# A change to a kernel

A Trainium2 kernel in raw Bass. Each change is traced through the code before it is run; then its result is given, and at the end why.

## The inputs

From the reference program:

~~~python
D_MODEL = 1024
BATCH = 1
SEQ = 256
DEPTH = 1
CHUNK = 64
N_ATTN_HEADS = 8
HEAD_DIM = 64
ATTN_WIDTH = N_ATTN_HEADS * HEAD_DIM
CONV_GROUPS = 8
CONV_WIDTH_CH = 512
CONV_K = 3
Q_BLOCK = 128
FFN_HIDDEN = int(math.ceil(8 * D_MODEL / 3 / 256) * 256)
RMS_EPS = 1e-6
_COLS = [ATTN_WIDTH, ATTN_WIDTH, ATTN_WIDTH, N_ATTN_HEADS,
         CONV_WIDTH_CH, CONV_WIDTH_CH, CONV_WIDTH_CH,
         D_MODEL, D_MODEL]
IN_COLS = sum(_COLS)
_SPLITS = list(np.cumsum(_COLS)[:-1])
MEM_LEN = 256
RET_HEADS = 4
RET_HEAD_DIM = 128
RET_WIDTH = RET_HEADS * RET_HEAD_DIM
DIFF_HEADS = 4
DIFF_HALF_DIM = 64
DIFF_V_DIM = 2 * DIFF_HALF_DIM
DIFF_WIDTH = DIFF_HEADS * DIFF_V_DIM
MIX_WIDTH = RET_WIDTH + DIFF_WIDTH
IN_COLS_2 = 4 * RET_WIDTH + 3 * DIFF_WIDTH
MEM_HEADS = 4
MEM_HEAD_DIM = D_MODEL // MEM_HEADS
D_FF = 2816
CHUNK_2 = 128
EPS = 1e-6
NEG_BIG = -1e30
_drawn_inputs = setup_inputs
def setup_inputs(seed=0):
    out = dict(first_inputs(seed))
    for name, value in second_inputs(seed + 1).items():
        if name != "x":
            out[name + "_2"] = value
    return out
def setup_inputs(seed=0):
    import zlib
    import numpy as np
    out = dict(_drawn_inputs(seed))
    spreads = {}
    factors = {'norm_ffn1_2': 8.0,
     'norm_mix_2': 4.164,
     'ret_norm_2': 8.0,
     'diff_q_norm_2': 8.0,
     'diff_k_norm_2': 8.0,
     'diff_norm_2': 64.0,
     'norm_mem_q_2': 8.0,
     'norm_mem_kv_2': 8.0,
     'mem_q_norm_2': 8.0,
     'mem_k_norm_2': 8.0,
     'norm_ffn2_2': 26.08,
     'norm_out_2': 8.384}
    for name, (base, spread) in spreads.items():
        noise = np.random.default_rng([zlib.crc32(name.encode()), seed]).standard_normal(out[name].shape)
        drawn = base * np.exp(spread * noise) if base else spread * noise
        out[name] = __import__('jax').numpy.asarray(drawn.astype(out[name].dtype))
    for name, factor in factors.items():
        out[name] = (out[name] * factor).astype(out[name].dtype)
    return out
~~~

## The kernel

This version passes the check below. Parts that the changes do not touch are left out, as marked.

~~~python
from contextlib import ExitStack
import concourse.bass as bass
from concourse import mybir
F32 = mybir.dt.float32
F32R = mybir.dt.float32r
ALU = mybir.AluOpType
ACT = mybir.ActivationFunctionType
AX = mybir.AxisListType.X
P = 128
T = 256
D = 1024
KD = D // P
HID = 2816
PAIRS = HID // (2 * P)
CH = 2048
RING = 3
EPS = 1e-6
LAM_INIT = 0.2
Q, K, V, GB, GC, HC, GATE_C, GATE_A = 0, 2, 4, 6, 8, 10, 12, 16
BR0, BR1, OUT1, MEMK = 20, 22, 24, 28
FFN = [32, 69, 128]
MEMV = 65
DQ, DK, RV, RQ, RK, DV, RG = 102, 104, 106, 108, 110, 112, 114
OUT2, MEMQ, OUTM = 116, 120, 124
CHUNKS = 161
FFN_CHUNKS = 3 * PAIRS
def upnum(c):
    n = c if c < BR0 else c - 4
    for b in FFN:
        if c >= b + FFN_CHUNKS:
            n -= PAIRS
    return n
UP_FFN = [28, 54, 102]
assert all(upnum(b) == u for b, u in zip(FFN, UP_FFN))
A_TOKX, A_F, A_LOGF, A_CUM = 0, 1, 2, 3
A_KMEM = [4, 5, 7, 8]
A_TOKM = 6
A_DIFF = [9, 11, 12, 13]
A_TOK2 = 10
A_MEAN = [14, 15]
A_VAR = [16, 17]
A_DOUT = [18, 19]
A_QMEM = [20, 21, 22, 23]
H_KMEM, H_DIFF, H_VAR, H_DOUT, H_QMEM = 0, 4, 8, 10, 12
G_MIX_PRE, G_MIX_POST, G_FFN_PRE, G_FFN_POST = 0, 8, 16, 24
G_FFN1, G_MIX2, G_MEMQ, G_MEMKV, G_FFN2, G_OUT = 32, 40, 48, 56, 64, 72
CONV, RETN, DIFN, MQN, MKN, DQN, DKN, LAMQ, LAMK, BF = 80, 92, 93, 94, 96, 98, 99, 100, 101, 102
C_ID, C_ONE, C_BD, C_TRI, C_CAUSAL, C_END = 0, 128, 256, 384, 640, 896
def build(nc, a, out):
    with ExitStack() as ctx:
        def sb(name, shape, dt=F32):
            return ctx.enter_context(nc.sbuf_tensor(name, shape, dt))
        def sem(name):
            return ctx.enter_context(nc.semaphore(name))
        stage = sb("stage", [P, RING, CH])
        w_hi = sb("w_hi", [P, RING, CH], F32R)
        w_lo = sb("w_lo", [P, RING, CH], F32R)
        x_T = sb("x_T", [P, KD, T])
        act_hi = sb("act_hi", [P, KD, T], F32R)
        act_lo = sb("act_lo", [P, KD, T], F32R)
# ... lines 61 to 71 left out
        tok_mem = sb("tok_mem", [P, 2])
        sq_acc = sb("sq_acc", [P, 2, T])
        sq_tmp = sb("sq_tmp", [P, 2, T])
        h_sq = sb("h_sq", [P, 2, T])
        h_std = sb("h_std", [P, 2, T])
        q_pad = sb("q_pad", [P, 2, 4, T])
        k_T = sb("k_T", [P, 4, T])
# ... lines 79 to 120 left out
        ident = const[:, C_ID:C_ID + P]
        ones = const[:, C_ONE:C_ONE + P]
        halves = const[:, C_BD:C_BD + P]
        tri = const[:, C_TRI:C_TRI + T]
# ... lines 125 to 130 left out
        bank = [ctx.enter_context(nc.psum_tensor(f"bank{i}", [P, 512], F32)) for i in range(8)]
        pair = [b[:, :].rearrange("p (a t) -> p a t", a=2) for b in bank]
        quad = [b[:, :].rearrange("p (a t) -> p a t", a=4) for b in bank]
        UP, SUM, AUX, ACC = 0, 2, 3, 4
# ... lines 135 to 139 left out
        zeroed, par_turned, par_ready = sem("zeroed"), sem("par_turned"), sem("par_ready")
        x_turned, x_done = sem("x_turned"), sem("x_done")
        act_hi_done, act_lo_done = sem("act_hi_done"), sem("act_lo_done")
        sq_done, sum_done, std_done, rs_done = sem("sq_done"), sem("sum_done"), sem("std_done"), sem("rs_done")
        aux_done, aux_free = sem("aux_done"), sem("aux_free")
        hsq_done, hn_done = sem("hsq_done"), sem("hn_done")
        wf_hi_done, wf_lo_done = sem("wf_hi_done"), sem("wf_lo_done")
        fz_done, fexp_done, fln_done = sem("fz_done"), sem("fexp_done"), sem("fln_done")
# ... lines 148 to 166 left out
        def store(engine, t, j):
            cols = slice(512 * j, 512 * j + 512)
            engine.dma_start(out[0, P * t:P * t + P, cols], natural[:, t, cols]).then_inc(stored, 16)
        @block.sync
        def _(sp):
            def slot(c):
                return c % RING
            def free(c):
                if isinstance(c, int) and c < RING:
                    return
                sp.wait_ge(lo_done, c - RING + 1)
            def whole(c, w, col, place):
                free(c)
                sp.dma_start(stage[:, place, :].rearrange("p (k n) -> p k n", k=KD),
                             w.rearrange("(k p) n -> p k n", p=P)[:, :, bass.ds(col, 2 * P)]
                             ).then_inc(landed[place], 16)
            def rows(c, w, r, n, col, width, place):
                free(c)
                sp.dma_start(stage[:, place, :].rearrange("p (k n) -> p k n", k=n),
                             w[bass.ds(r, n * P), col:col + width].rearrange("(k p) n -> p k n", p=P)
                             ).then_inc(landed[place], 16)
            def wholes(c, w, col, n):
                for i in range(n):
                    whole(c + i, w, col + 256 * i, slot(c + i))
            def feed_forward(base, w_g, g_col, w_u, u_col, w_d):
                whole(base, w_g, g_col, slot(base))
                whole(base + 1, w_u, u_col, slot(base + 1))
                with sp.Fori(0, PAIRS - 2) as t:
                    c = base + 2 + t * 3
                    whole(c, w_g, t * 256 + (g_col + 256), slot(base + 2))
                    rows(c + 1, w_d, t * 256, 2, 0, D, slot(base + 3))
                    whole(c + 2, w_u, t * 256 + (u_col + 256), slot(base + 4))
                last = base + FFN_CHUNKS - 1
                whole(last - 3, w_g, (PAIRS - 1) * 256 + g_col, slot(last - 3))
                whole(last - 2, w_u, (PAIRS - 1) * 256 + u_col, slot(last - 2))
                for i in range(2):
                    rows(last - 1 + i, w_d, (PAIRS - 2 + i) * 256, 2, 0, D, slot(last - 1 + i))
            sp.dma_start(natural, a["x"][0].rearrange("(t p) d -> p t d", p=P)).then_inc(x_landed, 16)
            wholes(Q, w_in, 0, 6)
            wholes(GB, w_in, 1544, 14)
            for i in range(4):
                rows(BR0 + i, a["w_branch"][0, i // 2], 0, 4, 512 * (i % 2), 512, slot(BR0 + i))
            wholes(OUT1, a["w_out"][0], 0, 4)
            wholes(MEMK, a["mem_w_kv_2"][0], 0, 4)
            feed_forward(FFN[0], a["w_gate_up"][0], 0, a["w_gate_up"][0], HID, a["w_down"][0])
            wholes(MEMV, a["mem_w_kv_2"][0], D, 4)
            feed_forward(FFN[1], a["ffn1_w1_2"][0], 0, a["ffn1_w3_2"][0], 0, a["ffn1_w2_2"][0])
            for c, col in ((DQ, 2048), (DK, 2560), (RV, 1024), (RQ, 0), (RK, 512), (DV, 3072), (RG, 1536)):
                wholes(c, w_in2, col, 2)
            wholes(OUT2, a["w_out_2"][0], 0, 4)
            wholes(MEMQ, a["mem_w_q_2"][0], 0, 4)
            wholes(OUTM, a["mem_w_o_2"][0], 0, 4)
            feed_forward(FFN[2], a["ffn2_w1_2"][0], 0, a["ffn2_w3_2"][0], 0, a["ffn2_w2_2"][0])
            for j in range(2):
                sp.wait_ge(nat_done[0], j + 1)
                store(sp, 0, j)
            sp.wait_ge(stored, 64)
        @block.tensor
        def _(pe):
            def three(dst, w, lo_w, x, lo_x, first, last, group=True):
                pe.matmul(dst, w, x, start=first, stop=False, skip_group_check=not group)
                pe.matmul(dst, w, lo_x, start=False, stop=False, skip_group_check=not group)
                return pe.matmul(dst, lo_w, x, start=False, stop=last, skip_group_check=not group)
            def up_bank(c, u):
                pe.wait_ge(lo_done, c + 1)
                if not isinstance(u, int) or u >= 2:
                    pe.wait_ge(up_free, u - 1)
            def up(c, hi, lo, ready=None, base=0, u=None, place=None, bank_no=None):
                u = upnum(c) if u is None else u
                place = c % RING if place is None else place
                dst = pair[UP + (u % 2 if bank_no is None else bank_no)]
                up_bank(c, u)
                wh = w_hi[:, place, :].rearrange("p (k n) -> p k n", k=KD)
# ... lines 240 to 247 left out
            def up_tok(c, hi, lo):
                u, place = upnum(c), c % RING
                up_bank(c, u)
                wh = w_hi[:, place, :].rearrange("p (k n) -> p k n", k=KD)
                wl = w_lo[:, place, :].rearrange("p (k n) -> p k n", k=KD)
                for t in range(2):
                    for k in range(KD):
                        xs = slice(t * P, t * P + P)
                        mm = three(pair[UP + u % 2][:, t, :], hi[:, k, xs], lo[:, k, xs],
                                   wh[:, k, :], wl[:, k, :], k == 0, k == KD - 1)
                mm.then_inc(used, 1)
            def sums(n):
                pe.wait_ge(sq_done, n + 1)
                if n:
                    pe.wait_ge(std_done, n)
                pe.matmul(bank[SUM][:, 0:T], ones, sq_acc[:, 0, :], start=True, stop=False)
                pe.matmul(bank[SUM][:, 0:T], ones, sq_acc[:, 1, :], start=False, stop=True).then_inc(sum_done, 1)
            def aux(n):
                if n:
                    pe.wait_ge(aux_free, n)
            def turn_rs(n, which, norm):
                pe.wait_ge(rs_done, norm + 1)
                aux(n)
                pe.transpose(bank[AUX][:, 0:P], which[:, 0:P], ident)
                pe.transpose(bank[AUX][:, P:2 * P], which[:, P:T], ident).then_inc(aux_done, 1)
            def head_norm(n, j, mat, both):
                pe.wait_ge(hsq_done, j + 1)
                aux(n)
                if both:
                    pe.matmul(bank[AUX][:, 0:T], mat, h_sq[:, 0, :], start=True, stop=False)
                    mm = pe.matmul(bank[AUX][:, 0:T], mat, h_sq[:, 1, :], start=False, stop=True)
                else:
                    mm = pe.matmul(bank[AUX][:, :], mat, h_sq[:, :, :], start=True, stop=True)
                mm.then_inc(aux_done, 1)
            def logits(g, first, bias):
                qt, b = g // 4, g % 4
                nk = P * (qt + 1)
                if qt:
                    pe.wait_ge(lg_free, first + g - 3)
                for par_ in range(2):
                    dst = pair[ACC + b][:, par_, 0:nk]
                    mm = pe.matmul(dst, q_pad[:, par_, b, qt * P:qt * P + P], k_T[:, b, 0:nk],
                                   start=True, stop=not bias)
                    if bias:
                        mm = pe.matmul(dst, sel[:, 2 * b + par_, :], negc[:, 0:nk], start=False, stop=True)
                mm.then_inc(lg_done, 1)
            def ffn_chunk(c, base, f, i, first, place):
# ... lines 295 to 298 left out
                last = first == "last"
                hid_hi, hid_lo = (act_hi, act_lo) if last else (ffn_hi, ffn_lo)
                for m in range(KD):
                    for k in range(2):
# ... lines 303 to 309 left out
            def feed_forward(f, prep, norm, extra=None):
                base, u0 = FFN[f], UP_FFN[f]
                up(base, act_hi, act_lo, act_lo_done, 8 * prep)
                if extra is not None:
                    extra()
                sums(norm)
                up(base + 1, act_hi, act_lo)
                s = [(base + 2 + j) % RING for j in range(3)]
                def body(t, first):
                    c = base + 2 + t * 3
                    up(c, act_hi, act_lo, u=u0 + 2 + t * 2, place=s[0], bank_no=0)
                    ffn_chunk(c + 1, base, f, t, first, s[1])
                    up(c + 2, act_hi, act_lo, u=u0 + 3 + t * 2, place=s[2], bank_no=1)
                body(0, "first")
                with pe.Fori(1, PAIRS - 2) as t:
                    body(t, "")
                t = PAIRS - 2
                c = base + 2 + t * 3
                up(c, act_hi, act_lo, u=u0 + 2 + t * 2, bank_no=0)
                up(c + 1, act_hi, act_lo, u=u0 + 3 + t * 2, bank_no=1)
                ffn_chunk(c + 2, base, f, t, "", (c + 2) % RING)
                ffn_chunk(base + FFN_CHUNKS - 1, base, f, PAIRS - 1, "last", (base + FFN_CHUNKS - 1) % RING)
            pe.wait_ge(const_landed, 16)
            pe.wait_ge(zeroed, 1)
            pe.wait_ge(par_landed, 16 * 24)
            pe.transpose(bank[SUM][:, 0:P], par_rows[:, :], ident).then_inc(par_turned, 1)
            pe.wait_ge(x_landed, 16)
            for b in range(4):
# ... lines 338 to 342 left out
            pe.wait_ge(par_ready, 2)
            pe.matmul(bank[SUM][:, 0:2], ones, lam_p, start=True, stop=True).then_inc(lam_done, 1)
            pe.wait_ge(lamx_done, 1)
            up(Q, act_hi, act_lo, act_lo_done, 0)
# ... lines 347 to 376 left out
            pe.wait_ge(aux_free, A_CUM + 1)
            pe.wait_ge(x_done, 4)
            pe.wait_ge(table_landed, 16)
            for g in range(4):
# ... lines 381 to 387 left out
            def turn_probs(e, tile, src, maps, e0):
                pe.wait_ge(p_done, tile + 1)
                if e >= 4 + e0:
                    pe.wait_ge(tp_free, e - 3)
                for i in range(4):
                    mm = pe.transpose(quad[ACC + (e - e0) % 4][:, i, :], src(maps + i), ident)
                mm.then_inc(tp_done, 1)
# ... lines 395 to 414 left out
            for j in range(4):
                c = BR0 + j
                pe.wait_ge(lo_done, c + 1)
                pe.wait_ge(mixlo_done, 6 if j == 0 else 8)
                if j >= 2:
                    pe.wait_ge(br_free, j - 1)
# ... lines 421 to 443 left out
            up(MEMK + 1, mix_hi, mix_lo)
            head_norm(A_KMEM[0], H_KMEM, ones, True)
            up(MEMK + 2, mix_hi, mix_lo)
            head_norm(A_KMEM[1], H_KMEM + 1, ones, True)
            turn_rs(A_TOKM, rs_mem, 1)
            up(MEMK + 3, mix_hi, mix_lo)
            head_norm(A_KMEM[2], H_KMEM + 2, ones, True)
            pe.wait_ge(memt_done, 4)
            feed_forward(0, 2, 3, lambda: head_norm(A_KMEM[3], H_KMEM + 3, ones, True))
            up_tok(MEMV, mix_hi, mix_lo)
            sums(4)
# ... lines 455 to 509 left out
                                   start=False, stop=True)
            mm.then_inc(pv_done, 1)
            up(RG + 1, act_hi, act_lo)
            for b in range(2):
                pe.wait_ge(ro_sum, b + 1)
                aux(A_MEAN[b])
                pe.matmul(bank[AUX][:, :], ones, ret_o[:, 2 * b:2 * b + 2, :], start=True, stop=True).then_inc(aux_done, 1)
            for b in range(2):
                head_norm(A_VAR[b], H_VAR + b, ones, False)
            for b in range(2):
                head_norm(A_DOUT[b], H_DOUT + b, ones, False)
            up(OUT2, mix_hi, mix_lo, mixlo_done, 8)
            for j in range(1, 4):
                up(OUT2 + j, mix_hi, mix_lo)
            up(MEMQ, act_hi, act_lo, act_lo_done, 40)
            up(MEMQ + 1, act_hi, act_lo)
            sums(7)
            def mem_scores(h):
                pe.wait_ge(hn_done, H_QMEM + h + 1)
                if h >= 2:
                    pe.wait_ge(exp_done, 4 + h - 1)
                for t in range(2):
                    for i in range(2):
                        mm = pe.matmul(pair[ACC][:, t, :] if h % 2 == 0 else pair[ACC + 1][:, t, :],
                                       mem_T[:, 2 * h + i, t * P:t * P + P], k_mem[:, 2 * h + i, :],
                                       start=i == 0, stop=i == 1)
                mm.then_inc(lg_done, 1)
            def mem_turn(h):
                pe.wait_ge(p_done, 4 + h + 1)
                for k in range(2):
                    for t in range(2):
                        mm = pe.transpose(pair[ACC + 2][:, k, t * P:t * P + P],
                                          p_mem[:, 2 * h + t, k * P:k * P + P], ident)
                mm.then_inc(tp_done, 1)
            def mem_values(h):
                pe.wait_ge(tp_free, 9 + h + 1)
                if h:
                    pe.wait_ge(mixlo_done, 16 + 2 * h)
                for e in range(2):
                    for k in range(2):
                        d0 = (2 * h + e) * P
                        mm = pe.matmul(pair[ACC + 3][:, e, :], v_mem[:, k, d0:d0 + P], p_memT[:, h % 2, k, :],
                                       start=k == 0, stop=k == 1)
                mm.then_inc(pv_done, 1)
            up(MEMQ + 2, act_hi, act_lo)
            head_norm(A_QMEM[0], H_QMEM, ones, True)
            up(MEMQ + 3, act_hi, act_lo)
            head_norm(A_QMEM[1], H_QMEM + 1, ones, True)
            mem_scores(0)
            head_norm(A_QMEM[2], H_QMEM + 2, ones, True)
            mem_scores(1)
            head_norm(A_QMEM[3], H_QMEM + 3, ones, True)
            mem_turn(0)
            mem_values(0)
            mem_scores(2)
            mem_turn(1)
            mem_values(1)
            mem_scores(3)
            mem_turn(2)
            mem_values(2)
            mem_turn(3)
            mem_values(3)
            up(OUTM, mix_hi, mix_lo, mixlo_done, 16)
            for j in range(1, 4):
                up(OUTM + j, mix_hi, mix_lo)
            feed_forward(2, 6, 8)
            pe.wait_ge(up_free, UP_FFN[2] + 2 * PAIRS)
            for j in range(2):
                for m in range(4):
                    pe.wait_ge(res_done, 4 * j + m + 1)
                    for t in range(2):
                        mm = pe.transpose(back[2 * j + t][:, m * P:m * P + P], m_T[:, 4 * j + m, t * P:t * P + P], ident)
                if j == 0:
                    mm.then_inc(res_turned, 1)
            mm.then_inc(res_turned, 1)
            pe.wait_ge(sq_done, 10)
            pe.wait_ge(hsq_done, 15)
            pe.wait_ge(std_done, 9)
            for t in range(2):
                parts = [s[:, i, t * P:t * P + P] for s in (sq_acc, h_sq) for i in range(2)]
                for i, s in enumerate(parts):
                    mm = pe.matmul(bank[SUM][:, t:t + 1], s, ones[:, 0:1], start=i == 0, stop=i == 3)
            mm.then_inc(sum_done, 1)
        @block.scalar
        def _(act):
            copy, table_exp = ACT.Copy, ACT.Exp
            def hi(c, place=None):
                place = c % RING if place is None else place
                if isinstance(c, int):
                    act.wait_ge(landed[place], 16 * (c // RING + 1))
                    if c >= RING:
                        act.wait_ge(used, c - RING + 1)
                    act.activation(w_hi[:, place, :], stage[:, place, :], copy).then_inc(hi_done, 1)
            def hi_in_loop(t, first):
                place = first % RING
                act.wait_ge(landed[place], t * 16 + 16 * (first // RING + 1))
                act.wait_ge(used, t * 3 + (first - RING + 1))
                act.activation(w_hi[:, place, :], stage[:, place, :], copy).then_inc(hi_done, 1)
            def gained(col, pairs_done, after):
                for b in range(KD):
                    act.wait_ge(x_done, pairs_done + b // 2 + 1)
                    if b == 0 and after:
                        act.wait_ge(used, after)
                    act.activation(act_hi[:, b, :], x_T[:, b, :], copy,
                                   scale=par[:, col + b:col + b + 1]).then_inc(act_hi_done, 1)
            def warm(function):
                act.activation(small[:, 6:7], eps, function)
            def deviation(n):
                act.wait_ge(sum_done, n + 1)
                if n:
                    act.wait_ge(rs_done, n)
                act.activation(std[:, :], bank[SUM][:, 0:T], ACT.Sqrt, bias=eps, scale=1.0 / D).then_inc(std_done, 1)
            def head_deviation(n, j, width, both):
                act.wait_ge(aux_done, n + 1)
                if j:
                    act.wait_ge(hn_done, j)
                to, of = (h_std[:, 0, :], bank[AUX][:, 0:T]) if both else (h_std[:, :, :], pair[AUX])
                act.activation(to, of, ACT.Sqrt, bias=eps, scale=1.0 / width).then_inc(aux_free, 1)
            def exps(tile, L, nk):
                act.wait_ge(max_done, tile + 1)
                o = 8 * (tile % 2)
                for m in range(8):
                    e = act.activation(L[:, m, 0:nk], L[:, m, 0:nk], table_exp, bias=nmax[:, o + m:o + m + 1],
                                       accum_out=psum_[:, o + m:o + m + 1])
                e.then_inc(exp_done, 1)
            def feed_forward(f):
                base, u0 = FFN[f], UP_FFN[f]
                def hidden(t, i):
                    act.wait_ge(up_free, t * 2 + (u0 + 2 * i + 1))
                    act.activation(silu, g_s, ACT.Silu).then_inc(silu_done, 1)
                def hidden_hi(t, i, after, to):
                    act.wait_ge(h_done, t + (f * PAIRS + i + 1))
                    if after is not None:
                        act.wait_ge(used, after)
                    act.activation(to, h_T, copy).then_inc(ffn_hi_done, 1)
                hidden(0, 0)
                hidden_hi(0, 0, None if f == 0 else FFN[f - 1] + FFN_CHUNKS, ffn_hi[:, :, :])
                with act.Fori(0, PAIRS - 2) as t:
                    hi_in_loop(t, base + 4)
                    hidden(t, 1)
                    hi_in_loop(t, base + 5)
                    hi_in_loop(t, base + 6)
                    hidden_hi(t, 1, t * 3 + (base + 4), ffn_hi[:, :, :])
                last = base + FFN_CHUNKS - 1
                hi(last - 1)
                hidden(PAIRS - 2, 1)
                hi(last)
                hidden_hi(PAIRS - 2, 1, last - 1, act_hi[:, 0:2, :])
                if last + 1 < CHUNKS:
                    hi(last + 1)
            act.dma_start(const[:, :], a["consts"][:, 0:C_END]).then_inc(const_landed, 16)
            act.wait_ge(zeroed, 1)
            def rows(r, n, src, cols=P, at=0):
                act.dma_start(par_rows[r:r + n, at:at + cols], src).then_inc(par_landed, 16)
            for r, name in ((G_MIX_PRE, "norm_mix_pre"), (G_MIX_POST, "norm_mix_post"), (G_FFN_PRE, "norm_ffn_pre"),
                            (G_FFN_POST, "norm_ffn_post"), (G_FFN1, "norm_ffn1_2"), (G_MIX2, "norm_mix_2"),
                            (G_MEMQ, "norm_mem_q_2"), (G_MEMKV, "norm_mem_kv_2"), (G_FFN2, "norm_ffn2_2"),
# ... lines 667 to 691 left out
            act.wait_ge(lam_done, 1)
            act.activation(lam_e, bank[SUM][:, 0:2], table_exp).then_inc(lamx_done, 1)
            hi(2)
            hi(3)
# ... lines 696 to 709 left out
            def conv_hi(b):
                act.wait_ge(y_done, b + 1)
                if b == 0:
                    act.wait_ge(aux_done, A_F + 1)
                act.activation(mix_hi[:, b, :], y_T[:, b % 2, :], copy).then_inc(mixhi_done, 1)
            def keep_probs(e, to):
                act.wait_ge(tp_done, e + 1)
                act.activation(to, quad[ACC + (e if e < 6 else e - 6) % 4], copy).then_inc(tp_free, 1)
            conv_hi(0)
            hi(16)
# ... lines 720 to 806 left out
            exps(2, L0, P)
            hi(113)
            exps(3, L1, T)
            hi(114)
            hi(115)
            keep_probs(6, p_T0[:, 0:4, 0:P])
            keep_probs(7, p_T0[:, 0:4, P:T])
            keep_probs(8, p_T1[:, 0:4, :])
            hi(116)
            hi(117)
            for i in range(2):
                act.wait_ge(up_free, upnum(RG + i) + 1)
                act.activation(rg_s[:, 2 * i:2 * i + 2, :], rg_s[:, 2 * i:2 * i + 2, :], ACT.Silu).then_inc(rg_done, 1)
            for b in range(2):
                head_deviation(A_VAR[b], H_VAR + b, P, False)
            for b in range(2):
                head_deviation(A_DOUT[b], H_DOUT + b, P, False)
            for b in range(4):
                src = ret_o if b < 2 else diff_o
                act.wait_ge(y_done, 4 + b + 1)
                if b == 0:
                    act.wait_ge(used, MEMV + 4)
                i = 2 * (b % 2)
                act.activation(mix_hi[:, 2 * b:2 * b + 2, :], src[:, i:i + 2, :], copy).then_inc(mixhi_done, 2)
            for c in range(118, 122):
                hi(c)
            gained(G_MEMQ, 16, RG + 2)
            hi(122)
            hi(123)
            deviation(7)
            hi(124)
            hi(125)
            def mem_exps(h):
                act.wait_ge(max_done, 4 + h + 1)
                for t in range(2):
                    i = 2 * h + t
                    e = act.activation(p_mem[:, i, :], pair[ACC + h % 2][:, t, :], table_exp, bias=nmax[:, i:i + 1],
                                       scale=1.0 / 16, accum_out=psum_[:, i:i + 1])
                e.then_inc(exp_done, 1)
            def mem_out(h):
                act.wait_ge(tp_done, 9 + h + 1)
                act.activation(p_memT[:, h % 2, :, :], pair[ACC + 2], copy).then_inc(tp_free, 1)
            def mem_hi(h):
                act.wait_ge(pv_done, 5 + h + 1)
                if h == 0:
                    act.wait_ge(used, OUT2 + 4)
                act.activation(mix_hi[:, 2 * h:2 * h + 2, :], pair[ACC + 3], copy).then_inc(mixhi_done, 2)
            head_deviation(A_QMEM[0], H_QMEM, T, True)
            hi(126)
            head_deviation(A_QMEM[1], H_QMEM + 1, T, True)
            mem_exps(0)
            head_deviation(A_QMEM[2], H_QMEM + 2, T, True)
            mem_exps(1)
            head_deviation(A_QMEM[3], H_QMEM + 3, T, True)
            mem_out(0)
            mem_hi(0)
            mem_exps(2)
            mem_out(1)
            mem_hi(1)
            mem_exps(3)
            mem_out(2)
            mem_hi(2)
            mem_out(3)
            mem_hi(3)
            for c in range(127, 130):
                hi(c)
            gained(G_FFN2, 20, MEMQ + 4)
            hi(130)
            deviation(8)
            warm(ACT.Silu)
            hi(131)
            feed_forward(2)
            warm(ACT.Sqrt)
            for b in range(KD):
                act.wait_ge(x_done, 24 + b // 2 + 1)
                if b == 6:
                    act.activation(h_sq[:, :, :], x_T[:, 6:8, :], ACT.Square).then_inc(hsq_done, 1)
                act.activation(m_T[:, b, :], x_T[:, b, :], copy, scale=par[:, G_OUT + b:G_OUT + b + 1]).then_inc(res_done, 1)
            act.wait_ge(sum_done, 10)
            act.activation(tok_std, bank[SUM][:, 0:2], ACT.Sqrt, bias=eps, scale=1.0 / D).then_inc(std_done, 1)
            act.wait_ge(rs_done, 10)
            for j in range(2):
                act.wait_ge(res_turned, j + 1)
                act.activation(natural[:, 0, 512 * j:512 * j + 512], back[2 * j][:, :], copy, scale=tok[:, 0:1]
                               ).then_inc(nat_done[0], 1)
            for j in range(2):
                act.wait_ge(nat_done[1], j + 1)
                store(act, 1, j)
        @block.vector
        def _(dve):
            steps = [0]
            def then(ins):
                steps[0] += 1
                ins.then_inc(dve_step, 1)
                dve.wait_ge(dve_step, steps[0])
            def over(r, n=2, p=slice(0, P)):
                return r[p, None, :].to_broadcast([p.stop - p.start, n, T])
            def lo(c):
                place = c % RING
                dve.wait_ge(hi_done, c + 1)
                dve.tensor_tensor(w_lo[:, place, :], stage[:, place, :], w_hi[:, place, :].bitcast(F32),
                                  ALU.subtract).then_inc(lo_done, 1)
            def lo_in_loop(t, first):
                place = first % RING
                dve.wait_ge(hi_done, t * 3 + (first + 1))
                dve.tensor_tensor(w_lo[:, place, :], stage[:, place, :], w_hi[:, place, :].bitcast(F32),
                                  ALU.subtract).then_inc(lo_done, 1)
            def gained(col, prep, blocks=range(KD)):
                for b in blocks:
                    dve.wait_ge(act_hi_done, 8 * prep + b + 1)
                    dve.scalar_tensor_tensor(act_lo[:, b, :], x_T[:, b, :], par[:, col + b:col + b + 1],
                                             act_hi[:, b, :].bitcast(F32), ALU.mult, ALU.subtract
                                             ).then_inc(act_lo_done, 1)
            def factor(n, to):
                dve.wait_ge(std_done, n + 1)
                dve.reciprocal(to[:, :], std[:, :]).then_inc(rs_done, 1)
                dve.wait_ge(rs_done, n + 1)
            def result(c):
                dve.wait_ge(used, c + 1)
                return pair[UP + upnum(c) % 2]
            def scaled(c, to, r):
                dve.tensor_tensor(to, result(c), over(r), ALU.mult).then_inc(up_free, 1)
            def scaled_tok(c, to, r):
                src = result(c)
                dve.tensor_scalar(to[0], src[:, 0, :], r[:, 0:1], None, ALU.mult)
                dve.tensor_scalar(to[1], src[:, 1, :], r[:, 1:2], None, ALU.mult).then_inc(up_free, 1)
            def keep_tok(n, to):
                dve.wait_ge(aux_done, n + 1)
                dve.tensor_copy(to[:, :], bank[AUX][:, 0:2 * P:P]).then_inc(aux_free, 1)
                dve.wait_ge(aux_free, n + 1)
            def head_norm(n, j, both, apply):
                dve.wait_ge(aux_free, n + 1)
                r = h_std[:, 0, :] if both else h_std[:, :, :]
                then(dve.reciprocal(r, r))
                apply(r).then_inc(hn_done, 1)
            def softmax_max(tile, L, nk):
                o = 8 * (tile % 2)
                dve.wait_ge(dve_step, steps[0])
                dve.tensor_reduce(nmax[:, o:o + 8], L[:, :, 0:nk], AX, ALU.max, negate=True).then_inc(max_done, 1)
            def inverse_sums(tile):
                o = 8 * (tile % 2)
                dve.wait_ge(exp_done, tile + 1)
                then(dve.reciprocal(prec[:, o:o + 8], psum_[:, o:o + 8]))
                return o
            def read_scores(g, first):
                qt, b = g // 4, g % 4
                nk = P * (qt + 1)
                L = L1 if qt else L0
                dve.wait_ge(lg_done, first + g + 1)
                for i in range(2):
                    m = 2 * b + i
                    src = pair[ACC + b][:, i, 0:nk]
                    if first == 0:
                        ins = dve.scalar_tensor_tensor(L[:, m, :], src, c_tok[:, qt, m:m + 1],
                                                       causal[:, T - nk:T], ALU.add, ALU.add)
                    else:
                        ins = dve.scalar_tensor_tensor(L[:, m, :], src, 0.125, alibi[:, b, T - nk:T],
                                                       ALU.mult, ALU.add)
                ins.then_inc(lg_free, 1)
                dve.wait_ge(lg_free, first + g + 1)
            def feed_forward(f):
                base, u0 = FFN[f], UP_FFN[f]
                def gate_part(t, i):
                    dve.wait_ge(used, t * 3 + (base + (2 + 3 * (i - 1) if i else 0) + 1))
                    dve.tensor_tensor(g_s, pair[UP], over(rs), ALU.mult).then_inc(up_free, 1)
                def up_part(t, i, chunk, to=ffn_lo[:, :, :], of=ffn_hi[:, :, :]):
                    n = f * PAIRS + i + 1
                    dve.wait_ge(used, t * 3 + (chunk + 1))
                    dve.tensor_tensor(u_s, pair[UP + 1], over(rs), ALU.mult).then_inc(up_free, 1)
                    dve.wait_ge(up_free, t * 2 + (u0 + 2 * i + 2))
                    dve.wait_ge(silu_done, t + n)
                    dve.tensor_tensor(h_T, u_s, silu, ALU.mult).then_inc(h_done, 1)
                    dve.wait_ge(ffn_hi_done, t + n)
                    dve.tensor_tensor(to, h_T, of.bitcast(F32), ALU.subtract).then_inc(ffn_lo_done, 1)
                gate_part(0, 0)
                up_part(0, 0, base + 1)
                with dve.Fori(0, PAIRS - 2) as t:
                    lo_in_loop(t, base + 4)
                    gate_part(t, 1)
                    lo_in_loop(t, base + 5)
                    lo_in_loop(t, base + 6)
                    up_part(t, 1, base + 4)
                last = base + FFN_CHUNKS - 1
                lo(last - 1)
                gate_part(PAIRS - 2, 1)
                lo(last)
                up_part(PAIRS - 2, 1, base + 3, act_lo[:, 0:2, :], act_hi[:, 0:2, :])
                if last + 1 < CHUNKS:
                    lo(last + 1)
            def down_ready(f, p):
                if p < 3:
                    dve.wait_ge(down_done, 3 * f + p + 1)
                else:
                    dve.wait_ge(used, FFN[f] + FFN_CHUNKS)
                return pair[ACC + p]
            def post_pair(p, col, count):
                for b in (2 * p, 2 * p + 1):
                    ins = dve.scalar_tensor_tensor(m_T[:, b, :], m_T[:, b, :], par[:, col + b:col + b + 1],
                                                   rs_post[:, :], ALU.mult, ALU.mult)
                then(ins)
                dve.tensor_tensor(x_T[:, 2 * p:2 * p + 2, :], x_T[:, 2 * p:2 * p + 2, :], m_T[:, 2 * p:2 * p + 2, :],
                                  ALU.add).then_inc(x_done, 1)
                dve.wait_ge(x_done, count + p + 1)
            dve.wait_ge(par_turned, 1)
            dve.tensor_copy(par[:, :], bank[SUM][:, 0:P]).then_inc(par_ready, 1)
            dve.wait_ge(par_ready, 1)
            dve.wait_ge(zeroed, 2)
# ... lines 1014 to 1016 left out
            for b in range(4):
                dve.wait_ge(x_turned, b + 1)
                dve.tensor_copy(x_T[:, 2 * b:2 * b + 2, :], pair[ACC + b]).then_inc(x_done, 1)
            dve.wait_ge(x_done, 4)
            lo(0)
            lo(1)
# ... lines 1023 to 1028 left out
            then(dve.tensor_tensor(lam, lam_e[:, 1:2], lam_e[:, 0:1], ALU.subtract))
            then(dve.tensor_scalar(lam, lam, -LAM_INIT, None, ALU.add))
            then(dve.tensor_scalar(par[:, DIFN:DIFN + 1], par[:, DIFN:DIFN + 1], 1.0 - LAM_INIT, None, ALU.mult))
            lo(2)
            lo(3)
            factor(0, rs)
            def query(c):
                src, b = result(c), 2 * (c - Q)
                dve.scalar_tensor_tensor(q_pad[0:64, 0, b:b + 2, :], src[0:64, :, :], 0.125, over(rs, p=slice(0, 64)),
                                         ALU.mult, ALU.mult)
                dve.scalar_tensor_tensor(q_pad[64:P, 1, b:b + 2, :], src[64:P, :, :], 0.125, over(rs, p=slice(64, P)),
                                         ALU.mult, ALU.mult).then_inc(up_free, 1)
# ... lines 1041 to 1050 left out
            dve.wait_ge(aux_free, A_F + 1)
            then(dve.tensor_scalar(fz[0:8, :], fz[0:8, :], par[0:8, BF:BF + 1], None, ALU.add))
            dve.scalar_tensor_tensor(fe[0:8, :], fz[0:8, :], -1.0, fz[0:8, :], ALU.mult, ALU.min).then_inc(fz_done, 1)
            scaled_tok(V, [v_tok[:, t, 0:256] for t in range(2)], tok)
# ... lines 1055 to 1086 left out
            def normal(tile, L, nk):
                o = inverse_sums(tile)
                dve.tensor_tensor(L[:, :, 0:nk], L[:, :, 0:nk], prec[:, o:o + 8, None].to_broadcast([P, 8, nk]), ALU.mult
                                  ).then_inc(p_done, 1)
            def conv(b):
                dve.wait_ge(z_done, b // 2 + 1)
                if b >= 2:
                    dve.wait_ge(mixhi_done, b - 1)
                y = y_T[:, b % 2, :]
                for j in range(3):
                    w = par[:, CONV + 4 * j + b:CONV + 4 * j + b + 1]
                    if j == 0:
                        then(dve.tensor_scalar(y, z_T[:, b, 0:T], w, None, ALU.mult))
                    else:
                        then(dve.scalar_tensor_tensor(y, z_T[:, b, j:j + T], w, y, ALU.mult, ALU.add))
                dve.tensor_tensor(y, y, gb_T[:, b, :], ALU.mult).then_inc(y_done, 1)
            def conv_lo(b):
                dve.wait_ge(mixhi_done, b + 1)
                dve.tensor_tensor(mix_lo[:, b, :], y_T[:, b % 2, :], mix_hi[:, b, :].bitcast(F32), ALU.subtract
                                  ).then_inc(mixlo_done, 1)
# ... lines 1107 to 1144 left out
            for j in range(2):
# ... lines 1146 to 1152 left out
                for i in range(2):
                    s = slice(4 * j + 2 * i, 4 * j + 2 * i + 2)
                    dve.tensor_tensor(gate_c[:, s, :], gate_c[:, s, :], gate_a[:, s, :], ALU.add).then_inc(merged, 1)
                for i in range(2):
                    s = slice(4 * j + 2 * i, 4 * j + 2 * i + 2)
# ... lines 1158 to 1161 left out
            def out1(p):
                dve.tensor_copy(m_T[:, 2 * p:2 * p + 2, :], result(OUT1 + p)).then_inc(up_free, 1)
# ... lines 1164 to 1180 left out
            def key_raw(j):
                scaled(MEMK + j, raw_k[:, 2 * j:2 * j + 2, :], rs_mem)
            def key(j):
                def apply(r):
                    for i in range(2):
                        ins = dve.scalar_tensor_tensor(k_mem[:, 2 * j + i, :], raw_k[:, 2 * j + i, :],
                                                       par[:, MKN + i:MKN + i + 1], r, ALU.mult, ALU.mult)
                    return ins
                head_norm(A_KMEM[j], H_KMEM + j, True, apply)
# ... lines 1190 to 1212 left out
            def memory_values(j):
                scaled_tok(MEMV + j, [v_mem[:, t, 256 * j:256 * j + 256] for t in range(2)], tok_mem)
# ... lines 1215 to 1237 left out
            def half_residual(f, count):
                for p in range(4):
                    src = down_ready(f, p)
                    xs = x_T[:, 2 * p:2 * p + 2, :]
                    dve.scalar_tensor_tensor(xs, src, 0.5, xs, ALU.mult, ALU.add).then_inc(x_done, 1)
                    dve.wait_ge(x_done, count + p + 1)
            lo(103)
            half_residual(1, 12)
# ... lines 1246 to 1249 left out
            def diff_raw(j):
                scaled(DQ + j, raw[:, 2 * j:2 * j + 2, :], rs)
            def diff_qk(j):
                def apply(r):
                    s = slice(2 * (j % 2), 2 * (j % 2) + 2)
                    src = raw[:, 2 * j:2 * j + 2, :]
                    if j >= 2:
                        return dve.scalar_tensor_tensor(k_T[:, s, :], src, par[:, DKN:DKN + 1], r, ALU.mult, ALU.mult)
                    for p, i in ((slice(0, 64), 0), (slice(64, P), 1)):
                        ins = dve.scalar_tensor_tensor(q_pad[p, i, s, :], src[p], par[p, DQN:DQN + 1], r[p],
                                                       ALU.mult, ALU.mult)
                    return ins
                head_norm(A_DIFF[j], H_DIFF + j, False, apply)
# ... lines 1263 to 1292 left out
            def difference(tile, L, nk):
                o = inverse_sums(tile)
                odd = prec[:, o + 1:o + 8:2]
                then(dve.tensor_scalar(odd, odd, lam, None, ALU.mult))
                then(dve.tensor_tensor(L[:, :, 0:nk], L[:, :, 0:nk], prec[:, o:o + 8, None].to_broadcast([P, 8, nk]), ALU.mult))
                dve.tensor_tensor(L[:, 0:8:2, 0:nk], L[:, 0:8:2, 0:nk], L[:, 1:8:2, 0:nk], ALU.add).then_inc(p_done, 1)
            difference(2, L0, P)
            scaled(RK + 1, rk_T[:, 2:4, :], rs)
# ... lines 1301 to 1320 left out
            for b in range(2):
                o = ret_o[:, 2 * b:2 * b + 2, :]
                dve.wait_ge(aux_done, A_MEAN[b] + 1)
                dve.scalar_tensor_tensor(o, pair[AUX], -1.0 / P, o, ALU.mult, ALU.add).then_inc(aux_free, 1)
                dve.wait_ge(aux_free, A_MEAN[b] + 1)
            for b in range(2):
# ... lines 1327 to 1340 left out
            for b in range(4):
                i = 2 * (b % 2)
                src = (ret_o if b < 2 else diff_o)[:, i:i + 2, :]
                dve.wait_ge(mixhi_done, 8 + 2 * b + 2)
                dve.tensor_tensor(mix_lo[:, 2 * b:2 * b + 2, :], src, mix_hi[:, 2 * b:2 * b + 2, :].bitcast(F32), ALU.subtract
                                  ).then_inc(mixlo_done, 2)
            def residual(c, p, count):
                xs = x_T[:, 2 * p:2 * p + 2, :]
                dve.tensor_tensor(xs, result(c), xs, ALU.add).then_inc(x_done, 1)
                dve.wait_ge(x_done, count + p + 1)
                dve.sem_inc(up_free, 1)
            for j in range(4):
                lo(118 + j)
                residual(OUT2 + j, j, 16)
            gained(G_MEMQ, 5)
            lo(122)
            lo(123)
            factor(7, rs)
            def mem_raw(j):
                scaled(MEMQ + j, raw[:, 2 * j:2 * j + 2, :], rs)
            def mem_query(j):
                def apply(r):
                    for i in range(2):
                        ins = dve.scalar_tensor_tensor(mem_T[:, 2 * j + i, :], raw[:, 2 * j + i, :],
                                                       par[:, MQN + i:MQN + i + 1], r, ALU.mult, ALU.mult)
                    return ins
                head_norm(A_QMEM[j], H_QMEM + j, True, apply)
            def mem_max(h):
                dve.wait_ge(lg_done, 16 + h + 1)
                then(dve.tensor_reduce(nmax[:, 2 * h:2 * h + 2], pair[ACC + h % 2], AX, ALU.max, negate=True))
                dve.tensor_scalar(nmax[:, 2 * h:2 * h + 2], nmax[:, 2 * h:2 * h + 2], 1.0 / 16, None, ALU.mult
                                  ).then_inc(max_done, 1)
            def mem_normal(h):
                dve.wait_ge(exp_done, 4 + h + 1)
                s = slice(2 * h, 2 * h + 2)
                then(dve.reciprocal(prec[:, s], psum_[:, s]))
                dve.tensor_tensor(p_mem[:, s, :], p_mem[:, s, :], prec[:, s, None].to_broadcast([P, 2, T]), ALU.mult
                                  ).then_inc(p_done, 1)
            def mem_lo(h):
                s = slice(2 * h, 2 * h + 2)
                dve.wait_ge(mixhi_done, 16 + 2 * h + 2)
                dve.tensor_tensor(mix_lo[:, s, :], pair[ACC + 3], mix_hi[:, s, :].bitcast(F32), ALU.subtract
                                  ).then_inc(mixlo_done, 2)
            mem_raw(0)
            mem_raw(1)
            lo(124)
            mem_raw(2)
            lo(125)
            mem_query(0)
            mem_raw(3)
            lo(126)
            mem_query(1)
            mem_max(0)
            mem_query(2)
            mem_max(1)
            mem_normal(0)
            mem_query(3)
            mem_normal(1)
            mem_lo(0)
            mem_max(2)
            mem_lo(1)
            mem_normal(2)
            mem_max(3)
            mem_lo(2)
            mem_normal(3)
            mem_lo(3)
            for j in range(4):
                if j < 3:
                    lo(127 + j)
                residual(OUTM + j, j, 20)
            gained(G_FFN2, 6)
            lo(130)
            factor(8, rs)
            lo(131)
            feed_forward(2)
            half_residual(2, 24)
            dve.wait_ge(std_done, 10)
            dve.reciprocal(tok[:, :], tok_std).then_inc(rs_done, 1)
            dve.wait_ge(rs_done, 10)
            for j in range(2):
                dve.wait_ge(res_turned, j + 1)
                dve.tensor_scalar(natural[:, 1, 512 * j:512 * j + 512], back[2 * j + 1][:, :], tok[:, 1:2], None, ALU.mult
                                  ).then_inc(nat_done[1], 1)
        @block.gpsimd
        def _(pool):
            steps = [0]
            def then(ins):
                steps[0] += 1
                ins.then_inc(pool_step, 1)
                pool.wait_ge(pool_step, steps[0])
            def squares(n, src, ready, base, pairs=4):
                for p in range(pairs):
                    pool.wait_ge(ready, base + p + 1)
                    if p == 0 and n:
                        pool.wait_ge(sum_done, n)
                    s = src[:, 2 * p:2 * p + 2, :]
                    if p == 0:
                        then(pool.tensor_tensor(sq_acc[:, :, :], s, s, ALU.mult))
                        continue
                    then(pool.tensor_tensor(sq_tmp[:, :, :], s, s, ALU.mult))
                    ins = pool.tensor_tensor(sq_acc[:, :, :], sq_acc[:, :, :], sq_tmp[:, :, :], ALU.add)
                    if p < pairs - 1:
                        then(ins)
                    else:
                        ins.then_inc(sq_done, 1)
            def head_squares(src, before):
                if before is not None:
                    pool.wait_ge(aux_done, before + 1)
                pool.tensor_tensor(h_sq[:, :, :], src, src, ALU.mult).then_inc(hsq_done, 1)
            pool.memset(par_rows[:, :], 0.0).then_inc(zeroed, 1)
            pool.memset(small[:, :], 0.0).then_inc(zeroed, 1)
            pool.memset(wf_hi.bitcast(F32), 0.0).then_inc(zeroed, 1)
            pool.memset(wf_lo.bitcast(F32), 0.0).then_inc(zeroed, 1)
            pool.memset(q_pad[:, :, :, :], 0.0).then_inc(zeroed, 1)
            pool.memset(logf[:, :], 0.0).then_inc(zeroed, 1)
            pool.memset(negc[:, :], 0.0).then_inc(zeroed, 1)
            pool.memset(z_T[:, :, 0:2], 0.0).then_inc(zeroed, 1)
            pool.memset(eps_t[:, :], EPS).then_inc(zeroed, 1)
            pool.memset(fe[:, :], 0.0).then_inc(zeroed, 1)
            squares(0, x_T, x_done, 0)
            for j in range(2):
                pool.wait_ge(up_free, upnum(HC + j) + 1)
                zs = z_T[:, 2 * j:2 * j + 2, 2:T + 2]
                pool.tensor_tensor(zs, zs, hc_T[:, j, :, :], ALU.mult).then_inc(z_done, 1)
            squares(1, mem_T, memt_done, 0)
            squares(2, m_T, up_free, upnum(OUT1))
            for j in range(3):
                pool.wait_ge(up_free, upnum(MEMK + j) + 1)
                head_squares(raw_k[:, 2 * j:2 * j + 2, :], A_KMEM[j - 1] if j else None)
            squares(3, x_T, x_done, 4)
            pool.wait_ge(up_free, upnum(MEMK + 3) + 1)
            head_squares(raw_k[:, 6:8, :], A_KMEM[2])
            squares(4, m_T, m_done, 0)
            squares(5, x_T, x_done, 8)
            pool.wait_ge(mem_lo_done, 8)
            pool.memset(q_pad[:, :, :, :], 0.0).then_inc(zeroed, 1)
            squares(6, x_T, x_done, 12)
            for j in range(4):
                pool.wait_ge(up_free, upnum(DQ + j) + 1)
                head_squares(raw[:, 2 * j:2 * j + 2, :], A_DIFF[j - 1] if j else A_KMEM[3])
            for b in range(2):
                pool.wait_ge(aux_free, A_MEAN[b] + 1)
                head_squares(ret_o[:, 2 * b:2 * b + 2, :], A_VAR[0] if b else A_DIFF[3])
            for b in range(2):
                pool.wait_ge(diff_done, b + 1)
                head_squares(diff_o[:, 2 * b:2 * b + 2, :], A_DOUT[0] if b else A_VAR[1])
            squares(7, x_T, x_done, 16)
            for j in range(4):
                pool.wait_ge(up_free, upnum(MEMQ + j) + 1)
                head_squares(raw[:, 2 * j:2 * j + 2, :], A_QMEM[j - 1] if j else A_DOUT[1])
            squares(8, x_T, x_done, 20)
            squares(9, x_T, x_done, 24, 3)
def constants():
    import numpy as np
    i = np.arange(P)
    q, k = np.arange(P)[:, None], np.arange(T)[None, :]
    tri = np.concatenate([i[:, None] <= i[None, :], np.ones((P, P))], 1)
    causal = np.where(P + q >= k, 0.0, -1e30)
    sel = (i[:, None, None] == np.arange(8)[None, :, None]) * np.ones((1, 1, P))
    dist = P + q - k
    slopes = 2.0 ** (-8.0 * np.arange(1, 5) / 4)
    alibi = np.where(dist[:, None, :] >= 0, -slopes[None, :, None] * dist[:, None, :], -1e30)
    rel = np.arange(T)[None, :] - i[:, None]
    gamma = 1.0 - 2.0 ** (-5.0 - np.arange(4))
    decay = np.where(rel[:, None, :] >= 0, gamma[None, :, None] ** np.maximum(rel, 0)[:, None, :], 0.0) * P ** -0.5
    parts = [np.eye(P), np.ones((P, P)), i[:, None] // 64 == i[None, :] // 64, tri, causal, sel, alibi, decay]
    return np.concatenate([np.asarray(x, np.float32).reshape(P, -1) for x in parts], 1)
def kernel(**inputs):
    import numpy as np
    import concourse.bacc as bacc
    from concourse.bass_utils import run_bass_kernel_spmd
    nc = bacc.Bacc("TRN2", target_bir_lowering=False, num_devices=1)
    arrays, args = {}, {}
    for name, value in {**inputs, "consts": constants()}.items():
        v = np.ascontiguousarray(value)
        arrays[f"in_{name}"] = v
        args[name] = nc.dram_tensor(f"in_{name}", v.shape, mybir.dt.from_np(v.dtype), kind="ExternalInput").ap()
    out = nc.dram_tensor("out_dram", (1, T, D), F32, kind="ExternalOutput").ap()
    build(nc, args, out)
    r = run_bass_kernel_spmd(nc, [arrays], core_ids=[0])
    return r.results[0]["out_dram"]
~~~

## The check

Each version is built for the chip and then run in the instruction-level simulator with its race detector on. The run must end, and the outputs must be finite and agree with the reference within bounds. A version can fail by a data race, a semaphore race, a deadlock, NaN or inf, wrong values, a read of memory that it has not written, or a refusal by the build. The simulator fills memory that was never written with NaN and refuses most reads of bytes that still belong to an earlier tile.

## Change 1, to the kernel above

~~~diff
--- before.py
+++ after.py
@@ -582,13 +582,12 @@
                 if j == 0:
                     mm.then_inc(res_turned, 1)
             mm.then_inc(res_turned, 1)
-            pe.wait_ge(sq_done, 10)
-            pe.wait_ge(hsq_done, 15)
+            pe.wait_ge(sq_done, 12)
             pe.wait_ge(std_done, 9)
             for t in range(2):
-                parts = [s[:, i, t * P:t * P + P] for s in (sq_acc, h_sq) for i in range(2)]
-                for i, s in enumerate(parts):
-                    mm = pe.matmul(bank[SUM][:, t:t + 1], s, ones[:, 0:1], start=i == 0, stop=i == 3)
+                for i in range(2):
+                    mm = pe.matmul(bank[SUM][:, t:t + 1], sq_acc[:, i, t * P:t * P + P], ones[:, 0:1],
+                                   start=i == 0, stop=i == 1)
             mm.then_inc(sum_done, 1)
         @block.scalar
         def _(act):
@@ -879,8 +878,9 @@
             warm(ACT.Sqrt)
             for b in range(KD):
                 act.wait_ge(x_done, 24 + b // 2 + 1)
-                if b == 6:
-                    act.activation(h_sq[:, :, :], x_T[:, 6:8, :], ACT.Square).then_inc(hsq_done, 1)
+                if b in (4, 6):
+                    act.activation((h_std if b == 4 else h_sq)[:, :, :], x_T[:, b:b + 2, :], ACT.Square
+                                   ).then_inc(hsq_done, 1)
                 act.activation(m_T[:, b, :], x_T[:, b, :], copy, scale=par[:, G_OUT + b:G_OUT + b + 1]).then_inc(res_done, 1)
             act.wait_ge(sum_done, 10)
             act.activation(tok_std, bank[SUM][:, 0:2], ACT.Sqrt, bias=eps, scale=1.0 / D).then_inc(std_done, 1)
@@ -1414,6 +1414,10 @@
             lo(131)
             feed_forward(2)
             half_residual(2, 24)
+            for i, squares in enumerate((h_std, h_sq)):
+                dve.wait_ge(sq_done, 10 + i)
+                dve.wait_ge(hsq_done, 17 + i)
+                dve.tensor_tensor(sq_acc[:, :, :], sq_acc[:, :, :], squares[:, :, :], ALU.add).then_inc(sq_done, 1)
             dve.wait_ge(std_done, 10)
             dve.reciprocal(tok[:, :], tok_std).then_inc(rs_done, 1)
             dve.wait_ge(rs_done, 10)
@@ -1489,7 +1493,7 @@
                 pool.wait_ge(up_free, upnum(MEMQ + j) + 1)
                 head_squares(raw[:, 2 * j:2 * j + 2, :], A_QMEM[j - 1] if j else A_DOUT[1])
             squares(8, x_T, x_done, 20)
-            squares(9, x_T, x_done, 24, 3)
+            squares(9, x_T, x_done, 24, 2)
 def constants():
     import numpy as np
     i = np.arange(P)
~~~

### Trace

1. The hunks in order.
 - PE tail: `pe.wait_ge(sq_done, 10)` becomes 12, `pe.wait_ge(hsq_done, 15)` goes, and each token half now has two matmuls from `sq_acc` into `bank[SUM][:, t:t+1]` instead of four from `sq_acc` and `h_sq`.
 - ACT tail: `Square` now runs at b = 4 into `h_std` from `x_T[:, 4:6]`, and at b = 6 into `h_sq` from `x_T[:, 6:8]`. Both increment `hsq_done`.
 - DVE tail: two in-place adds into `sq_acc`, waiting on `sq_done` and `hsq_done`, each incrementing `sq_done`.
 - Pool tail: `squares(9, ..., 24, 3)` becomes 2 pairs.

2. Does every block enter the sum once? Pool p = 0 waits for `x_done` 25 and squares blocks 0-1 into `sq_acc`. At p = 1 it waits for 26, puts blocks 2-3 in `sq_tmp` and adds. ACT b = 4 covers blocks 4-5 and b = 6 covers blocks 6-7. The DVE adds `h_std`, then `h_sq`. That is eight blocks, each once, and the ones-column matmul sums the partitions. `sq_acc` keeps two lanes, and the PE adds lanes 0 and 1 for each t. The arithmetic is complete.

3. What is `sq_done` at each point? Each `squares(n)` call increments it once, at p == pairs - 1. With pairs = 2 that is p = 1, so the `ins.then_inc(sq_done, 1)` branch is still reached. Calls n = 0 to 9 give 10. The DVE trip i = 0 waits for 10 and makes 11; trip i = 1 waits for 11 and makes 12; the PE waits for 12. Pool has no increment after the tenth, and the DVE cannot add before it, so the value 10 comes only from Pool and 11 and 12 only from the DVE. The earlier PE waits, `sq_done >= n + 1` with n up to 8, are below this range. Two engines increment the semaphore, but in a fixed order.

4. What is `hsq_done` when ACT starts? Pool's block is printed whole: MEMK gives 3 + 1, DQ/DK 4, the `ret_o` pair 2, the `diff_o` pair 2, MEMQ 4, which totals 16. This agrees with `H_QMEM = 12` and `pe.wait_ge(hsq_done, j + 1)` reaching 16. ACT then makes 17 at b = 4 and 18 at b = 6, matching `17 + i`.
 The removed constant 15 disagrees with that count. It was already met by Pool's 16 and ordered nothing about ACT's square. In the earlier version that order came through `res_done` 8, incremented by later ACT copies on a strict FIFO queue. The removed wait therefore carried no needed order, and the PE no longer reads `h_sq` here.

5. Can ACT's seventeenth increment overtake Pool's sixteenth? ACT at b = 4 first waits for `x_done` 27. Pool's sixteenth releases `head_norm(A_QMEM[3], ...)` on the PE, whose `aux_done` releases ACT's fourth `head_deviation`. That precedes the tail on ACT's own queue. The increments are ordered, and so the DVE's wait for 17 means `h_std` has been written.

6. Is `h_std` free when ACT overwrites it? Its last use is `mem_query(3)`: ACT writes `h_std[:, 0, :]`, the DVE takes the reciprocal in place under `then`, and the two `apply` instructions read it. The second of them increments `hn_done` to 16. `mem_scores(3)` on the PE waits for `hn_done` 16, and its `lg_done` leads through `mem_max(3)`, `mem_exps(3)` and the later attention steps to OUTM, the residuals and the last feed-forward. The first `apply` precedes the second on the DVE, whose queue the Trainium skill gives as strict FIFO. `x_done` 27 lies past all of this. The shape [P, 2, T] in F32 equals `x_T[:, 4:6, :]`, and no later reader wants a deviation there.

7. Is `h_sq` free at b = 6? Its last Pool write is the sixteenth head square, and its last PE read is `head_norm(A_QMEM[3])`, whose increment ACT has consumed. The new write comes after that, and the DVE reads it only after `hsq_done` 18.

8. Do the new reads of `x_T` meet a writer? At b = 4 the wait is 24 + 2 + 1 = 27, the increment that `half_residual(2, 24)` attaches to p = 2, blocks 4-5. At b = 6 it is 28, for p = 3, blocks 6-7. Nothing writes `x_T` afterwards.

9. Do accesses to `sq_acc` overlap across engines? Pool's first write in `squares(9)` waits for `sum_done` 9, which is `sums(8)` complete on the PE. Its add is preceded by a `then` on both the `sq_acc` and `sq_tmp` writes, and carries the tenth `sq_done`. The DVE starts after it. The second DVE add reads what the first wrote, and the Trainium skill warns that the pipeline DRAIN alone does not make that safe; here `dve.wait_ge(sq_done, 11)` is a completion wait on the first add. The PE reads after 12. All accesses are chained.

10. Is there a cycle of waits? The DVE finishes `half_residual` (`x_done` 28) before the new waits, so ACT and Pool do not depend on those adds to get `x_done`. ACT's square at b = 4 and at b = 6 each precede that block's `res_done` copy, and ACT waits for `sum_done` 10 only after the loop. The PE needs `res_done` 8 for its transposes, then `sq_done` 12. Pool needs only `x_done` 26 and `sum_done` 9. Then the PE gives `sum_done` 10, ACT `std_done` 10, the DVE `rs_done` 10. No edge runs back: the DVE's `res_turned` waits come later and the PE increments `res_turned` before the sums.

11. Does the PSUM use hold? `pe.wait_ge(std_done, 9)` stays, so ACT's read of `bank[SUM]` in `deviation(8)` is finished. Group t = 0 closes with stop at i = 1 before t = 1 starts. The start flag of t = 1 clears bits over the bank, but the Trainium skill says data stays, and t = 0 receives no more matmuls. ACT reads both columns after the last matmul.

12. Operand legality: the DVE adds are F32, SBUF to SBUF, all starting at partition 0, so neither the quadrant hang nor a shape mismatch applies. ACT `Square` was already used in this place. The loop name `squares` is local to the vector function, while Pool defines its own in another function. The left-out lines (among them part of `ffn_chunk`, and the definition of `back`) are untouched, and Pool's increments of `sq_done` and `hsq_done` used here do not depend on them, since Pool's block is complete.

13. The riskiest access is ACT's write of `h_std` at b = 4, closed by `act.wait_ge(x_done, 24 + b // 2 + 1)` downstream of `hn_done` 16. The next is the DVE's read of it, closed by `dve.wait_ge(hsq_done, 17 + i)` with 16 exact Pool increments beneath. No fault was found, and the change is expected to pass.

Verdict before the run: it passes the check (chance of passing: 95 in 100).

### Result

The version passed the check.

## Why change 1 passed

A near version failed with a data race:

~~~text
RaceCondition: Single-core race (core 0)
READ(sq_tmp) without proper synchronization with prior op WRITE(sq_tmp) which is Activation instruction #439, but this READ is only synchronized with Activation instructions through #433.
Prior Instruction I-6578 : ACT Activation wait:S[sq_done]>=10 out=[dt.float32@sq_tmp_set:[[512, 128], [1, 512]]] in=[dt.float32@x_T_set+1024:[[2048, 128], [1, 512]], 0, 1, 0] func=ActivationFunctionType.Square  update:S[hsq_done]++1
[cut]
~~~

From that version to this one:

~~~diff
--- before.py
+++ after.py
@@ -879,8 +879,6 @@
             for b in range(KD):
                 act.wait_ge(x_done, 24 + b // 2 + 1)
-                if b == 4:
-                    act.wait_ge(sq_done, 10)
                 if b in (4, 6):
-                    act.activation((sq_tmp if b == 4 else h_sq)[:, :, :], x_T[:, b:b + 2, :], ACT.Square
+                    act.activation((h_std if b == 4 else h_sq)[:, :, :], x_T[:, b:b + 2, :], ACT.Square
                                    ).then_inc(hsq_done, 1)
                 act.activation(m_T[:, b, :], x_T[:, b, :], copy, scale=par[:, G_OUT + b:G_OUT + b + 1]).then_inc(res_done, 1)
@@ -1417,7 +1415,7 @@
             feed_forward(2)
             half_residual(2, 24)
-            for i, squares in enumerate((sq_tmp, h_sq)):
+            for i, squares in enumerate((h_std, h_sq)):
                 dve.wait_ge(sq_done, 10 + i)
-                dve.wait_ge(hsq_done, 15 + i)
+                dve.wait_ge(hsq_done, 17 + i)
                 dve.tensor_tensor(sq_acc[:, :, :], sq_acc[:, :, :], squares[:, :, :], ALU.add).then_inc(sq_done, 1)
             dve.wait_ge(std_done, 10)
~~~

The likeliest place to break was the DVE's read of ACT's squares. `hsq_done` is shared with Pool, whose printed calls increment it 3 + 1 + 4 + 2 + 2 + 4 = 16 times. ACT's squares are therefore increments 17 and 18, and `dve.wait_ge(hsq_done, 17 + i)` cannot be met without them.

The near version waited for `15 + i`, that is 15 and 16, which Pool's head squares alone satisfy. The message shows the result: ACT writes `sq_tmp` with `Square` (`update:S[hsq_done]++1`), and the read is synchronized with ACT only through #433, before #439. The reading instruction is not printed. It is likely the DVE's first `tensor_tensor`, since ACT's write itself carries `wait:S[sq_done]>=10`, the tenth increment, which comes after Pool's last read of `sq_tmp`. The buffer also differs between the versions, but changing it would not order a wait that Pool already meets (not run).

The kernel before change 1, which passes, also has `pe.wait_ge(hsq_done, 15)`. There `pe.wait_ge(res_done, 4 * j + m + 1)`, reaching 8, protected the read: ACT increments it on copies queued after its square.

The deciding rule comes from the code's count: a wait orders a read only if its value needs the writer's own increment or one that follows the write, as `res_done` does.

On a chip. No chip run of this version is shown, and a pass in the simulator leaves that open.

The trace in hindsight. The forecast was right. Step 4 decided it: it counted Pool's 16 increments, placed ACT's at 17 and 18, and explained why the old 15 was harmless. Step 5 showed through `aux_done` that ACT cannot increment before Pool's sixteenth, and steps 6 and 9 closed the reuse of `h_std` and the accesses to `sq_acc`. 

Steps 3 and 4 count only printed increments; ACT and DVE lines are left out, though the printed `H_QMEM` waits agree with 16. The pass settles in the simulator the doubts about count, reuse of `h_std` and deadlock.

To carry over. When a reduction moves to another engine and its wait uses a semaphore that a second engine also increments, count every earlier increment and check that the wait's value can be reached only with the new writer's own.
